# A change to a kernel

A Trainium2 kernel in raw Bass. Each change is traced through the code before it is run; then its result is given, and at the end why.

## The inputs

From the reference program:

~~~python
D_MODEL = 1024
BATCH = 1
SEQ = 512
DEPTH = 2
GRID_W = 64
CTX_LEN = 256
MIX_WIDTH = D_MODEL
NA_HEADS = 6
NA_HEAD_DIM = 64
NA_WIDTH = NA_HEADS * NA_HEAD_DIM
NA_WIN_H = 8
NA_WIN_W = 16
NA_QBLOCK = 16
NA_STRIP = NA_QBLOCK + NA_WIN_W
DIFF_HEADS = 4
DIFF_QK_DIM = 48
DIFF_V_DIM = 2 * DIFF_QK_DIM
DIFF_WIDTH = DIFF_HEADS * DIFF_V_DIM
DIFF_QBLOCK = 128
ROPE_BASE = 10000.0
CONV_WIDTH = MIX_WIDTH - NA_WIDTH - DIFF_WIDTH
CONV_TAPS = 31
COL_SPLITS = (NA_WIDTH, NA_WIDTH, DIFF_WIDTH, DIFF_WIDTH,
              NA_WIDTH, NA_WIDTH, DIFF_WIDTH, DIFF_WIDTH,
              CONV_WIDTH, CONV_WIDTH, CONV_WIDTH)
IN_COLS = 4 * NA_WIDTH + 4 * DIFF_WIDTH + 3 * CONV_WIDTH
EPS = 1e-6
NEG_INF = -1e30
CHUNK = 64
NORM_EPS = 1e-6
FFN_HALF = 0.5
D_FF = 2816
A_HEAD_DIM = 64
A_WIDTH = D_MODEL // 2
A_HEADS = A_WIDTH // A_HEAD_DIM
W_LORA = 64
A_LORA = 64
G_LORA = 128
GN_EPS = 64e-5
A_PROJ = 3 * A_WIDTH + W_LORA + A_LORA + G_LORA
B_WIDTH = D_MODEL // 2
B_BLOCKS = 8
def setup_inputs(seed=0):
    out = dict(first_inputs(seed))
    for name, value in second_inputs(seed + 1).items():
        if name != "x":
            out[name + "_2"] = value
    return out
def setup_inputs(seed=0):
    import zlib
    import numpy as np
    out = dict(_drawn_inputs(seed))
    spreads = {}
    factors = {'na_rpb': 8.0,
     'diff_lq1': 3.847,
     'diff_lk1': 3.18,
     'conv_b': 3.907,
     'conv_ln_b': 6.978,
     'l0_k_k_2': 34.151,
     'l0_k_a_2': 4.872,
     'l0_lnx_b_2': 5.23,
     'l0_gate_a_b_2': 8.0,
     'l0_gate_x_b_2': 8.0,
     'l0_ffn2_post_g_2': 3.397,
     'l1_ffn1_post_g_2': 3.596,
     'l1_ffn2_pre_g_2': 3.256,
     'l1_ffn2_post_g_2': 4.622,
     'l1_mix_post_g_2': 3.031}
    for name, (base, spread) in spreads.items():
        noise = np.random.default_rng([zlib.crc32(name.encode()), seed]).standard_normal(out[name].shape)
        drawn = base * np.exp(spread * noise) if base else spread * noise
        out[name] = __import__('jax').numpy.asarray(drawn.astype(out[name].dtype))
    for name, factor in factors.items():
        out[name] = (out[name] * factor).astype(out[name].dtype)
    return out
~~~

## The kernel

This version passes the check below. Parts that the changes do not touch are left out, as marked.

~~~python
import itertools
import math
from contextlib import ExitStack
import numpy as np
import concourse.bass as bass
from concourse import mybir
P = 128
D = 1024
DT = D // P
T = 512
TC = 256
TA = T + TC
# ... lines 13 to 55 left out
    at, out = 0, {}
# ... lines 57 to 105 left out
class Counts:
    def __init__(self, new):
        self.new, self.sems, self.count, self.value, self.final = new, {}, {}, {}, False
        self.latest = None
    def begin(self, final):
        self.count, self.final = {}, final
# ... lines 112 to 121 left out
    def at(self, *event):
        return self.value[event] if self.final else (None, 0)
    def last(self):
        return self.latest
class Quick:
    def __init__(self, e, final):
        self.e, self.final, self.reached, self.w = e, final, {}, 0
    def wait_ge(self, sem, value):
        if self.final and self.reached.get(id(sem), 0) < value:
            self.reached[id(sem)] = value
            self.e.wait_ge(sem, value)
# ... lines 133 to 140 left out
def build(nc, ins, out_dram):
# ... lines 142 to 145 left out
    ADD, SUB, MUL, MAX = ALU.add, ALU.subtract, ALU.mult, ALU.max
    ctx = ExitStack()
    with ctx:
# ... lines 149 to 151 left out
        sig, also, at, last = counts.sig, counts.also, counts.at, counts.last
# ... lines 153 to 164 left out
        psum = ctx.enter_context(nc.psum_tensor("banks", [P, 4096], f32))
        banks = [psum[:, 512 * i:512 * i + 512] for i in range(8)]
# ... lines 167 to 252 left out
        def rest_of_weights(q, e, n, more=None, dve=False):
            while q.w <= ahead(n, more):
                m = q.w
                q.w += 1
                if order[m][2] and dve == ("ffn" in order[m][0]):
                    hi, lo = split_bufs(m)
                    q.wait_ge(*at("weights hi", m))
                    e.tensor_tensor(lo, raw_of(m), hi.bitcast(f32), SUB).then_inc(
                        *sig("w_split_dve" if dve else "w_split", "weights", m))
                    also("raw free", m)
# ... lines 263 to 277 left out
        class Squares:
# ... lines 279 to 286 left out
            def square(self, q, e, s, j, src):
                w = src.shape[-1]
                c0 = self.spans[s][1][0]
                if self.on_pe:
                    i = self.order().index((s, j))
                    if i >= 2:
                        q.wait_ge(*at(*self.tag, "read", *self.order()[i - 2]))
                    e.activation(self.slot_at(i)[:, 0:w], src, ACT.Square).then_inc(
                        *sig("square", *self.tag, "square", s, j))
                    return
                if j == 0:
                    e.activation(self.acc[:, c0:c0 + w], src, ACT.Square).then_inc(*sig("square", *self.tag, "square", s, j))
                    return
                i = self.order().index((s, j))
                for s2, j2 in self.order()[max(i - 2, 0):i - 1]:
                    if j2 == DT - 1:
                        q.wait_ge(*at(*self.tag, "sum", s2))
                    elif j2:
                        q.wait_ge(*at(*self.tag, "added", s2, j2))
                e.activation(self.slot_at(i)[:, 0:w], src, ACT.Square).then_inc(*sig("square", *self.tag, "square", s, j))
# ... lines 307 to 310 left out
            def added(self, q, e, s, j):
                c0, c1 = self.spans[s][1]
                a = self.acc[:, c0:c1]
                q.wait_ge(*at(*self.tag, "square", s, j))
# ... lines 315 to 318 left out
            def pe(self, q, e, s):
                c0, c1 = self.spans[s][1]
                bank = banks[self.bank0 + s][:, 0:c1 - c0]
                if self.on_pe:
                    for j in range(DT):
                        q.wait_ge(*at(*self.tag, "square", s, j))
# ... lines 325 to 330 left out
                q.wait_ge(*at(*self.tag, "square", s, DT - 1))
# ... lines 332 to 341 left out
        class Norm:
            def __init__(self, tag, total, gain, shift, x_event, place, on_pe):
                self.tag, self.total, self.gain, self.shift, self.x_event = tag, total, gain, shift, x_event
                sq = [place.take(T) for _ in range(2)]
                self.squares = Squares((tag, "x"), total, sq, place.take(TA), place.take(TA), 4, on_pe)
# ... lines 347 to 351 left out
            def pe(self, q, e):
                for s in range(len(spans(self.total))):
                    self.squares.pe(q, e, s)
            def act_squares(self, q, e, first, lead):
                for s in range(len(spans(self.total))):
                    for i, j, c0, c1 in self.each(s):
                        q.wait_ge(*at(*self.x_event(s, j)))
                        self.squares.square(q, e, s, j, X(j, s))
                    if s == 0:
                        self.squares.root(q, e, s)
                        round_weights(q, e, first, lead - 1)
            def act(self, q, e):
                for s in range(len(spans(self.total))):
                    for i, j, c0, c1 in self.each(s):
# ... lines 366 to 368 left out
                        if i == 2:
                            self.squares.root(q, e, 1)
            def dve(self, q, e):
                for s in range(len(spans(self.total))):
                    q.wait_ge(*at(self.tag, "x", "rstd", s))
                    for i, j, c0, c1 in self.each(s):
# ... lines 375 to 377 left out
                        e.scalar_tensor_tensor(self.full[i % 3][:, 0:c1 - c0], X(j, s), self.gain(j, s),
                                               self.squares.rs[:, c0:c1], MUL, MUL).then_inc(
# ... lines 380 to 387 left out
                e.scalar_tensor_tensor(h_lo[:, j, c0:c1], self.full[i % 3][:, 0:c1 - c0], self.shift(j, s),
                                       h_hi[:, j, c0:c1].bitcast(f32), ADD, SUB).then_inc(
                    *sig("h_lo", self.tag, "lo", i))
            def pool(self, q, e, first, lead):
                if self.squares.on_pe:
                    return
                for s in range(len(spans(self.total))):
                    for j in range(1, DT - 1):
                        self.squares.added(q, e, s, j)
                    rest_of_weights(q, e, first, lead - 1)
            def last_ctx(self):
                return self.tag, "full", 2 * DT - 1
            def hi(self, k, c0, c1):
                return h_hi[:, k, c0:c1]
            def lo_of(self, k, c0, c1):
                return h_lo[:, k, c0:c1]
            def hi_ready(self, q, k, s):
                q.wait_ge(*at(self.tag, "hi", s * DT + k))
            def lo_ready(self, q, k, s):
                q.wait_ge(*at(self.tag, "lo", s * DT + k))
        class Unscaled:
            def __init__(self, tag, gain, x_event, place):
                self.tag, self.gain, self.x_event = tag, gain, x_event
                sq = [place.take(T) for _ in range(2)]
                self.squares = Squares((tag, "x"), T, sq, place.take(T), place.take(T), 4)
                self.rs = self.squares.rs
            def act(self, q, e, j):
                q.wait_ge(*at(*self.x_event(0, j)))
                e.activation(g_hi[:, j, :], X(j, 0), ACT.Identity, scale=self.gain(j)).then_inc(
                    *sig("h_hi", self.tag, "hi", j))
                self.squares.square(q, e, 0, j, X(j, 0))
            def dve(self, q, e, j):
                q.wait_ge(*at(self.tag, "hi", j))
                e.scalar_tensor_tensor(g_lo[:, j, :], X(j, 0), self.gain(j), g_hi[:, j, :].bitcast(f32), MUL,
                                       SUB).then_inc(*sig("h_lo", self.tag, "lo", j))
            def pool(self, q, e):
                for j in range(1, DT - 1):
                    self.squares.added(q, e, 0, j)
            def scaled(self, q):
                q.wait_ge(*at(self.tag, "x", "rstd", 0))
            def hi(self, k, c0, c1):
                return g_hi[:, k, c0:c1]
            def lo_of(self, k, c0, c1):
                return g_lo[:, k, c0:c1]
            def hi_ready(self, q, k, s):
                q.wait_ge(*at(self.tag, "hi", k))
            def lo_ready(self, q, k, s):
                q.wait_ge(*at(self.tag, "lo", k))
        class AddNormed:
            def __init__(self, tag, total, gain, y, place, place_rs=None):
                self.tag, self.total, self.gain, self.y = tag, total, gain, y
                sq = [place.take(T) for _ in range(2)]
                acc = place.take(total)
                self.squares = Squares((tag, "y"), total, sq, acc, (place_rs or place).take(total), 6)
            def act(self, q, e):
                for s in range(len(spans(self.total))):
                    self.squares.root(q, e, s)
            def dve(self, q, e, s, j):
                c0, c1 = spans(self.total)[s]
                x, y = X(j, s), self.y[:, j, c0:c1]
                q.wait_ge(*at(self.tag, "y", "rstd", s))
                e.scalar_tensor_tensor(y, y, self.gain(j, s), self.squares.rs[:, c0:c1], MUL, MUL).then_inc(
                    *sig("post_step", self.tag, "step", s, j))
                q.wait_ge(*last())
                e.tensor_tensor(x, x, y, ADD).then_inc(*sig("x_new", self.tag, "x", s, j))
        class Border:
            def __init__(self, add, norm):
                self.add, self.norm = add, norm
                self.tiles = [(s, j) for s in range(len(spans(add.total))) for j in range(DT)]
                self.unscaled = isinstance(norm, Unscaled)
            def act(self, q, e, after):
                first, lead = after.first, after.LEAD
                self.add.act(q, e)
                round_weights(q, e, first, lead - 1)
                if self.unscaled:
                    for j in range(DT):
                        self.norm.act(q, e, j)
                    round_weights(q, e, first + lead + 1, 0)
                    self.norm.squares.root(q, e, 0)
                else:
# ... lines 468 to 476 stand in the diff
                    self.norm.dve(q, e, DT - 1)
                    after.lead_dve(q, e)
                    rest_of_weights(q, e, after.first + after.LEAD + 1, 0, dve=True)
                else:
                    self.norm.dve(q, e)
            def pool(self, q, e, first, lead):
                rest_of_weights(q, e, first, lead - 1)
                if self.unscaled:
                    self.norm.pool(q, e)
                    rest_of_weights(q, e, first + lead + 1, 0)
        class Project:
            def __init__(self, names, width, norm, total):
                self.pieces = [piece_no[n] for n in names]
                self.width, self.norm, self.total = width, norm, total
                self.first = Groups.made
                self.behind = {}
                Groups.made += len(names) * len(spans(total))
            def group(self, m, s):
                return self.first + m * len(spans(self.total)) + s
            def bank(self, m, s):
                c0, c1 = spans(self.total)[s]
                return banks[self.group(m, s) % 4][0:self.width, 0:c1 - c0]
            def each(self):
                for m in range(len(self.pieces)):
                    for s, (c0, c1) in enumerate(spans(self.total)):
                        yield m, s, c0, c1, self.group(m, s), self.bank(m, s)
            def lead_pe(self, q, e, lead):
                for s, (c0, c1) in enumerate(spans(self.total)):
                    for k in range(DT):
                        o = slice(k * self.width, (k + 1) * self.width)
                        self.norm.hi_ready(q, k, s)
                        for m in range(lead):
                            w_hi, w_lo = split_weights(q, self.pieces[m])
                            if k == 0 and self.group(m, s) >= 4:
                                q.wait_ge(*at("evicted", self.group(m, s) - 4))
                            mm(e, self.bank(m, s), w_hi[:, o], self.norm.hi(k, c0, c1), k == 0, False)
                            mm(e, self.bank(m, s), w_lo[:, o], self.norm.hi(k, c0, c1), False, False)
                        self.norm.lo_ready(q, k, s)
                        for m in range(lead):
                            w_hi, w_lo = split_bufs(self.pieces[m])
                            t = mm(e, self.bank(m, s), w_hi[:, o], self.norm.lo_of(k, c0, c1), False, k == DT - 1)
                            if k == DT - 1:
                                t.then_inc(*sig("projected", "projected", self.group(m, s)))
                                also("weights used", self.pieces[m])
            def hi_first_pe(self, q, e, m):
                w_hi, w_lo = split_bufs(self.pieces[m])
                out, (c0, c1) = self.bank(m, 0), spans(self.total)[0]
                q.wait_ge(*at("weights hi", self.pieces[m]))
                q.wait_ge(*at("evicted", self.group(m, 0) - 4))
                for k in range(DT):
                    o = slice(k * self.width, (k + 1) * self.width)
                    mm(e, out, w_hi[:, o], self.norm.hi(k, c0, c1), k == 0, False)
                    mm(e, out, w_hi[:, o], self.norm.lo_of(k, c0, c1), False, False)
                q.wait_ge(*at("weights", self.pieces[m]))
                for k in range(DT):
                    o = slice(k * self.width, (k + 1) * self.width)
                    t = mm(e, out, w_lo[:, o], self.norm.hi(k, c0, c1), False, k == DT - 1)
                t.then_inc(*sig("projected", "projected", self.group(m, 0)))
                also("weights used", self.pieces[m])
            def pe(self, q, e, behind=None, lead=0):
                if lead:
                    self.lead_pe(q, e, lead)
                    for m in range(lead):
                        self.mod_pe(q, e, m)
                for m, s, c0, c1, u, out in self.each():
                    if m < lead:
                        continue
                    if lead and m == lead and isinstance(self.norm, Unscaled):
                        self.hi_first_pe(q, e, m)
                        self.norm.squares.pe(q, e, 0)
                        continue
                    w_hi, w_lo = split_weights(q, self.pieces[m])
                    if u >= 4:
                        q.wait_ge(*at("evicted", u - 4))
                    for k in range(DT):
                        self.norm.hi_ready(q, k, s)
                        self.norm.lo_ready(q, k, s)
                        o = slice(k * self.width, (k + 1) * self.width)
                        t = mm3(e, out, w_hi[:, o], w_lo[:, o], self.norm.hi(k, c0, c1), self.norm.lo_of(k, c0, c1),
                                k == 0, k == DT - 1)
                    t.then_inc(*sig("projected", "projected", u))
# ... lines 558 to 565 left out
        class ToTokens:
# ... lines 567 to 597 left out
            def act(self, q, e, by_columns=None):
                for i, (m, s, c0, c1, u, bank) in enumerate(self.groups):
                    round_weights(q, e, self.p.pieces[m])
                    q.wait_ge(*at("projected", u))
                    if i >= 2:
                        q.wait_ge(*at("turned", self.turns[i - 2][-1][0]))
                    out = self.ring[i % 2][0:self.p.width, 0:c1 - c0]
                    if by_columns is not None and s == 0:
                        out, bank = by_columns.by_columns(out), by_columns.by_rows(bank)
                    e.activation(out, bank, ACT.Copy).then_inc(*sig("evicted_act", "evicted", u))
            def dve_scaled(self, q, e):
                for i, (m, s, c0, c1, u, bank) in enumerate(self.groups):
                    q.wait_ge(*at("projected", u))
                    if i >= 2:
                        q.wait_ge(*at("turned", self.turns[i - 2][-1][0]))
                    e.tensor_tensor(self.ring[i % 2][0:self.p.width, 0:c1 - c0], bank, self.p.norm.rs, MUL).then_inc(
                        *sig("evicted_dve", "evicted", u))
                    if i:
                        self.copy(q, e, i - 1)
                self.copy(q, e, i)
            def copy(self, q, e, i):
                m, w = self.groups[i][0], self.p.width
                for t, where, tokens in self.turns[i]:
                    n = len(tokens)
                    q.wait_ge(*at("turned", t))
                    e.tensor_copy(self.v[:, where:where + n, m * w:(m + 1) * w],
                                  banks[4 + t % 2][:, 0:n * w].rearrange("p (q w) -> p q w", q=n)).then_inc(
                        *sig("turn_evicted_dve", "turn evicted", t))
            def dve(self, q, e, beside=None):
                for i in range(len(self.groups)):
                    self.copy(q, e, i)
                    if beside is not None:
                        beside(i)
            def pool(self, q, e):
                for n in self.p.pieces:
                    rest_of_weights(q, e, n)
        class ProjectOut:
            def __init__(self, tag, names_of, k_tiles, total, y, squares, ready, add=False, final=True, lead=()):
                self.tag, self.k_tiles, self.total, self.y, self.squares = tag, k_tiles, total, y, squares
                self.names = [[(piece_no[name, index], n_k) for name, index, n_k in names_of(m)] for m in range(DT)]
                self.ready, self.add, self.final, self.lead = ready, add, final, lead
                self.first = Groups.made
                Groups.made += DT * len(spans(total))
            def group(self, m, s):
                return self.first + m * len(spans(self.total)) + s
            def piece(self, m, k):
                for n, n_k in self.names[m]:
                    if k < n_k:
                        return n, k
                    k -= n_k
            def steps(self, q, e):
                steps = list(self.lead)
                steps += [(m, k) for m in range(DT) for k in range(len(self.k_tiles)) if (m, k) not in self.lead]
                groups, pieces = [m for m, k in steps], [self.piece(m, k)[0] for m, k in steps]
                for i, (m, k) in enumerate(steps):
                    n, kk = self.piece(m, k)
                    w_hi, w_lo = split_weights(q, n)
                    z_hi, z_lo = self.k_tiles[k]
                    r, w = z_hi.shape[0], slice(kk * P, (kk + 1) * P)
                    first, stop = m not in groups[:i], m not in groups[i + 1:]
                    for s, (c0, c1) in enumerate(spans(self.total)):
                        u = self.group(m, s)
                        if first and u >= 4:
                            q.wait_ge(*at("evicted", u - 4))
                        self.ready(q, k)
                        t = mm3(e, banks[u % 4][:, 0:c1 - c0], w_hi[0:r, w], w_lo[0:r, w], z_hi[:, c0:c1],
                                z_lo[:, c0:c1], first, stop)
                        if stop:
                            t.then_inc(*sig("projected", "projected", u))
                    if n not in pieces[i + 1:]:
                        if not stop:
                            t.then_inc(*sig("projected"))
                        also("weights used", n)
                    yield
            def pe(self, q, e, steps=None):
                for _ in steps or self.steps(q, e):
                    pass
                if self.final:
                    for s in range(len(spans(self.total))):
                        self.squares.pe(q, e, s)
            def dve(self, q, e):
                for m in range(DT):
                    for n, _ in self.names[m]:
                        rest_of_weights(q, e, n, dve=True)
                    for s, (c0, c1) in enumerate(spans(self.total)):
# ... lines 683 to 688 stand in the diff
                            e.tensor_copy(yy, b).then_inc(*sig("evicted_dve", "evicted", u))
            def act(self, q, e):
                for m in range(DT):
                    for n, _ in self.names[m]:
# ... lines 693 to 700 stand in the diff
                        rest_of_weights(q, e, n)
                    if self.final and 1 < m:
                        for s in range(len(spans(self.total))):
                            self.squares.added(q, e, s, m - 1)
            def finished(self):
                return "projected", self.group(DT - 1, len(spans(self.total)) - 1)
        class Split:
            def __init__(self, tag, tiles):
                self.tag, self.tiles = tag, tiles
            def hi(self, q, e, i):
                hi, lo, src = self.tiles[i]
                e.activation(hi, src, ACT.Copy).then_inc(*sig("z_hi", self.tag, "z hi", i))
            def act(self, q, e):
                for i in range(len(self.tiles)):
                    self.hi(q, e, i)
            def lo(self, q, e, name, i):
                hi, lo, src = self.tiles[i]
                q.wait_ge(*at(self.tag, "z hi", i))
                e.tensor_tensor(lo, src, hi.bitcast(f32), SUB).then_inc(*sig(name, self.tag, "z lo", i))
            def dve(self, q, e):
                for i in range(1, len(self.tiles), 2):
                    self.lo(q, e, "z_lo_dve", i)
            def pool(self, q, e):
                for i in range(0, len(self.tiles), 2):
                    self.lo(q, e, "z_lo_pool", i)
            def ready(self, q, k):
                q.wait_ge(*at(self.tag, "z hi", k))
                q.wait_ge(*at(self.tag, "z lo", k))
        class Ffn:
            LEAD = 4
            def __init__(self, name, f, x_event):
                self.name, self.f = name, f
                self.tag = name
                place = Area()
                n_half = FT // 2
                self.a_hi, self.a_lo = place.take(n_half, T, dtype=f32r), place.take(n_half, T, dtype=f32r)
                self.sg, self.a = ([place.take(T) for _ in range(2)] for _ in range(2))
                self.norm = Unscaled(name, lambda j: col(name + "_pre", j), x_event, Area(pre_at))
                self.add = AddNormed(name, T, lambda j, s: half_g[:, f, j:j + 1], y_sb, Area(post_at))
                self.halves = []
                for half in range(2):
                    project = Project([(name + "_w_in", half * FT + c) for c in range(FT)], P, self.norm, T)
                    out = ProjectOut(
                        name, lambda m, half=half: [(name + f"_w_out{half}", 2 * m, FFN_K[0]),
                                                    (name + f"_w_out{half}", 2 * m + 1, FFN_K[1])],
                        [(self.a_hi[:, k, :], self.a_lo[:, k, :]) for k in range(n_half)], T, y_sb, self.add.squares,
                        lambda q, k, half=half: q.wait_ge(*at(name, "a", half, k)), add=(half == 1), final=(half == 1))
                    self.halves.append((project, out))
                self.first = self.halves[0][0].pieces[0]
            def x_event(self, s, j):
                return self.tag, "x", s, j
            def lead_dve(self, q, e):
                for m, s, c0, c1, u, bank in itertools.islice(self.halves[0][0].each(), self.LEAD):
                    q.wait_ge(*at("projected", u))
                    e.tensor_copy((self.a if m % 2 else self.sg)[m // 2], bank).then_inc(
                        *sig("evicted_dve", "evicted", u))
            def pe(self, q, e):
                for half, (project, out) in enumerate(self.halves):
                    project.pe(q, e, lead=0 if half else self.LEAD)
                    out.pe(q, e)
            def act(self, q, e):
                for half, (project, out) in enumerate(self.halves):
                    for m, s, c0, c1, u, bank in project.each():
                        round_weights(q, e, project.pieces[m])
                        if m % 2:
                            j = m // 2
                            sg, a = self.sg[j % 2], self.a[j % 2]
                            q.wait_ge(*at(self.tag, "gate", half, j))
                            e.activation(sg, sg, ACT.Silu).then_inc(*sig("ffn_silu", self.tag, "silu", half, j))
                            q.wait_ge(*at(self.tag, "product", half, j))
                            if half and j == 0:
                                q.wait_ge(*at(*self.halves[0][1].finished()))
                            e.activation(self.a_hi[:, j, :], a, ACT.Copy).then_inc(*sig("a_hi", self.tag, "a hi", half, j))
                    if half:
                        e.preload_act_table_set("natural_log_exp_and_others")
                    out.act(q, e)
            def dve(self, q, e):
                for half, (project, out) in enumerate(self.halves):
                    self.norm.scaled(q)
                    for m, s, c0, c1, u, bank in project.each():
                        rest_of_weights(q, e, project.pieces[m], dve=True)
                        j = m // 2
                        sg, a = self.sg[j % 2], self.a[j % 2]
                        lead = not half and m < self.LEAD
                        q.wait_ge(*at("evicted" if lead else "projected", u))
# ... lines 786 to 808 left out
            def pool(self, q, e):
                for project, out in self.halves:
                    for n in project.pieces:
                        rest_of_weights(q, e, n)
                    out.pool(q, e)
        class Modulation:
# ... lines 815 to 829 left out
            def begin_pe(self, q, e, norm):
# ... lines 831 to 834 left out
                for k in range(DT):
# ... lines 836 to 839 left out
                    if k == 4:
                        norm.squares.pe(q, e, 0)
# ... lines 842 to 844 left out
                norm.squares.pe(q, e, 1)
# ... lines 846 to 924 left out
        class NaStage:
# ... lines 926 to 1013 left out
            def act(self, q, e):
                for m, s, c0, c1, u, bank in self.k_of.each():
                    round_weights(q, e, self.k_of.pieces[m])
                    q.wait_ge(*at("projected", u))
# ... lines 1018 to 1021 left out
                for m, s, c0, c1, u, bank in self.g_of.each():
                    round_weights(q, e, self.g_of.pieces[m])
                    q.wait_ge(*at("projected", u))
# ... lines 1025 to 1056 left out
            def dve(self, q, e):
# ... lines 1058 to 1060 left out
                for m, s, c0, c1, u, bank in self.q_of.each():
                    q.wait_ge(*at("projected", u))
# ... lines 1063 to 1133 left out
            def pool(self, q, e):
# ... lines 1135 to 1137 left out
                for project in (self.k_of, self.v_of.p, self.g_of, self.q_of):
                    for n in project.pieces:
                        rest_of_weights(q, e, n)
                self.fetch_bias(q, e, 2)
        class LateStage:
            def __init__(self, l, total, place, mix, norm, mod):
# ... lines 1144 to 1168 left out
                self.ln_at = {"mean": 1, "square": (1, 3), "sum": (2, 4), "root": (2, 4), "silu": 6} if two else {
                    "mean": 0, "square": (0,), "sum": (1,), "root": (1,), "silu": 2}
# ... lines 1171 to 1176 left out
            def conv_act(self, q, e):
                k = 0
                for project, m, piece, s, c0, c1, u, bank in self.conv_parts():
                    round_weights(q, e, project.pieces[piece])
                    if 2 <= m < 4:
                        q.wait_ge(*at("projected", u))
# ... lines 1183 to 1187 left out
                    if m >= 4:
                        q.wait_ge(*at("projected", u))
                        e.activation(self.mix[:, 3 + m, c0:c1], bank, ACT.Silu).then_inc(
                            *sig("evicted_act", "evicted", u))
            def conv_dve(self, q, e):
# ... lines 1193 to 1195 left out
                for project, m, piece, s, c0, c1, u, bank in self.conv_parts():
                    a, n = self.starts[c0], c1 - c0
                    if m < 2:
                        q.wait_ge(*at("projected", u))
# ... lines 1200 to 1214 left out
            def rot_pe(self, q, e, project, name, i, m, s):
                q.wait_ge(*at("evicted", project.group(m, s)))
# ... lines 1217 to 1234 left out
            def rope_act(self, q, e, project, name, dst):
# ... lines 1236 to 1241 left out
                for m, s, c0, c1, u, bank in project.each():
                    round_weights(q, e, project.pieces[m])
                    q.wait_ge(*at("projected", u))
# ... lines 1245 to 1262 left out
            def rope_pool(self, q, e, project, name, dst):
                for n in project.pieces:
                    rest_of_weights(q, e, n)
                    for i, m, s in self.rotated(project):
# ... lines 1267 to 1269 left out
                        q.wait_ge(*at("evicted", project.group(m, s)))
# ... lines 1271 to 1370 left out
            def act(self, q, e, out_piece, drain):
# ... lines 1372 to 1378 left out
                for g, (m, s, c0, c1, u, bank) in enumerate(self.g_of.each()):
                    round_weights(q, e, self.g_of.pieces[m])
                    q.wait_ge(*at("projected", u))
# ... lines 1382 to 1497 left out
            def pool(self, q, e, out_piece):
                for project in self.conv_of:
                    for n in project.pieces:
                        rest_of_weights(q, e, n)
# ... lines 1502 to 1504 left out
                for n in self.g_of.pieces + [out_piece]:
                    rest_of_weights(q, e, n)
# ... lines 1507 to 1513 left out
            def ln_pe(self, q, e, g):
                for s, c0, c1, w, a in self.ln_parts():
# ... lines 1516 to 1523 left out
                    if g == self.ln_at["sum"][s]:
                        q.wait_ge(*at(self.tag, "ln centred", s, 1))
                        for m in range(2):
                            q.wait_ge(*at(self.tag, "ln square", s, m))
                            mm(e, banks[4 + s][:, 0:w], ones, self.ln_squares(s, w)[m], m == 0, m == 1).then_inc(
                                *sig("ln_mm", self.tag, "ln sum", s, m))
            def ln_act(self, q, e, g):
                eps = const[:, CONSTS["eps"][0]:CONSTS["eps"][0] + 1]
                for s, c0, c1, w, a in self.ln_parts():
# ... lines 1533 to 1541 left out
                    if g == self.ln_at["square"][s]:
                        for m in range(2):
# ... lines 1544 to 1546 left out
                            e.activation(self.ln_squares(s, w)[m], self.y[:, m, a:a + w], ACT.Square).then_inc(
                                *sig("ln_act", self.tag, "ln square", s, m))
# ... lines 1549 to 1578 left out
        class FirstLayer:
            LAST, EARLY = 6, (0, 1, 2, 3, 4, 5, 7, 8)
            def __init__(self, l, total, x_event, mod):
# ... lines 1582 to 1601 left out
                self.add = AddNormed(self.tag, total, lambda j, s: gp[l][:, j, s:s + 1], y, Area(h_at), place)
# ... lines 1603 to 1606 left out
                self.out = ProjectOut(self.tag, lambda m: [(f"w_out{l}", 2 * m, W_OUT_K[0]),
                                                           (f"w_out{l}", 2 * m + 1, W_OUT_K[1])],
                                      z, total, y, self.add.squares, self.split.ready,
                                      lead=[(0, k) for k in self.EARLY] + [(1, k) for k in self.EARLY[:W_OUT_K[0]]])
                self.first, self.LEAD = self.na.k_of.pieces[0], 2
            def x_event(self, s, j):
                return self.tag, "x", s, j
            def begin_act(self, q, e):
                self.mod.begin_act(q, e)
                self.norm.act_squares(q, e, self.first, self.LEAD)
# ... lines 1617 to 1670 left out
        class OutOfMixer:
            def __init__(self, tag, w_name, z, parts, gain, lead):
                self.split = Split(tag, [(*part, tile) for part, tile in zip(parts, z)])
                self.add = AddNormed(tag, T, lambda j, s: col(gain, j), y_sb, Area(post_at))
                self.out = ProjectOut(tag, lambda m: [(w_name, m, 8)], parts, T, y_sb, self.add.squares, self.split.ready,
                                      lead=lead)
                self.first = piece_no[w_name, 0]
        class EvenMixer:
            RING = 6
            LEAD = 4
            NORM_AT = {1: "mean", 3: "var", 5: "gate"}
            def __init__(self, x_event):
# ... lines 1683 to 1715 left out
                squares = self.norm.squares
                self.side = [squares.sq[0], squares.sq[1], squares.acc, self.lo_t]
# ... lines 1718 to 1737 left out
                self.add = self.out.add
# ... lines 1739 to 1829 left out
            def pe(self, q, e):
                self.shifted.pe(q, e, lambda q, e, m, s: self.early_pe(q, e, m), lead=self.LEAD)
# ... lines 1832 to 1871 left out
            def early_pe(self, q, e, i):
# ... lines 1873 to 1881 left out
                if i == 11:
                    self.per_head(q, e, lambda p: self.side[p], (self.tag, "kk square"), "kk")
# ... lines 1884 to 2008 left out
            def norm_pe(self, q, e, c, name):
# ... lines 2010 to 2015 left out
                if name == "var":
                    q.wait_ge(*at(self.tag, "y square", c))
# ... lines 2018 to 2079 left out
            def lead_dve(self, q, e):
                for m, s, c0, c1, u, bank in itertools.islice(self.shifted.each(), self.LEAD):
                    q.wait_ge(*at("projected", u))
                    e.tensor_copy(self.pa[:, RW_ORDER[m], 1:T + 1], bank).then_inc(*sig("evicted_dve", "evicted", u))
            def early_act(self, q, e, i):
# ... lines 2085 to 2092 left out
                if i in (9, 10):
# ... lines 2094 to 2100 left out
                    for p in (0, 1) if i == 9 else (2, 3):
                        q.wait_ge(*at(self.tag, "kk raw", p))
                        e.activation(self.side[p], self.kk[:, p, :], ACT.Square).then_inc(
                            *sig("rwkv_step", self.tag, "kk square", p))
# ... lines 2105 to 2172 left out
            def square_act(self, q, e, c):
                q.wait_ge(*at(self.tag, "left", "mean", c))
                e.activation(self.in_pairs(self.rhs), self.y_of(c), ACT.Square).then_inc(
                    *sig("rwkv_step", self.tag, "y square", c))
# ... lines 2177 to 2184 left out
            def rglru_act(self, q, e):
                tm = self.pa[:, 13, 1:T + 1]
                for p in range(4):
# ... lines 2188 to 2211 left out
                    e.activation(tm, gb, ACT.Square).then_inc(*sig("rglru_act", self.tag, "gb square", p))
# ... lines 2213 to 2220 left out
            def dve(self, q, e):
                self.norm.scaled(q)
                for m, s, c0, c1, u, bank in self.shifted.each():
                    x = self.pa[:, RW_ORDER[m], 1:T + 1]
                    q.wait_ge(*at("evicted" if m < self.LEAD else "projected", u))
                    if m < self.LEAD:
# ... lines 2227 to 2234 left out
                for m, s, c0, c1, u, bank in self.plain.each():
                    q.wait_ge(*at("projected", u))
# ... lines 2237 to 2445 left out
            def rglru_dve(self, q, e):
                tm, xc, a_t, u_t = self.pa[:, 13, 1:T + 1], self.xc, self.a_t, self.u_t
                for p in range(4):
# ... lines 2449 to 2469 left out
                    e.tensor_tensor(xb, a_t, a_t, MUL).then_inc(*sig("rglru_dve", self.tag, "a square", p))
                    yield
                    q.wait_ge(*at(self.tag, "a square", p))
# ... lines 2473 to 2481 left out
                    q.wait_ge(*at(self.tag, "gb square", p))
# ... lines 2483 to 2493 left out
            def pool(self, q, e):
# ... lines 2495 to 2501 left out
                for m, s, c0, c1, u, bank in self.shifted.each():
                    rest_of_weights(q, e, self.shifted.pieces[m])
# ... lines 2504 to 2509 left out
                for i, n in enumerate(self.plain.pieces):
                    rest_of_weights(q, e, n)
# ... lines 2512 to 2520 left out
                for c in range(NCH):
# ... lines 2522 to 2537 left out
                    if c:
                        if c == 1:
                            rest_of_weights(q, e, self.out.first)
# ... lines 2541 to 2543 left out
        class StickBreaking:
            LEAD = 4
# ... lines 2546 to 2549 left out
            def __init__(self, x_event):
# ... lines 2551 to 2570 left out
                self.add = self.out.add
# ... lines 2572 to 2581 left out
            def pe(self, q, e):
                self.qk_of.pe(q, e, lead=self.LEAD)
# ... lines 2584 to 2663 left out
            def lead_dve(self, q, e):
                for m, s, c0, c1, u, bank in itertools.islice(self.qk_of.each(), self.LEAD):
                    q.wait_ge(*at("projected", u))
# ... lines 2667 to 2682 left out
            def dve(self, q, e):
                self.norm.scaled(q)
                for m, s, c0, c1, u, bank in self.qk_of.each():
                    x, scale = self.qk[:, m, :], HD ** -0.5 if m < 8 else 1.0
                    q.wait_ge(*at("evicted" if m < self.LEAD else "projected", u))
                    if m < self.LEAD:
# ... lines 2689 to 2744 left out
            def pool(self, q, e):
                for n in self.qk_of.pieces:
                    rest_of_weights(q, e, n)
                self.v_of.pool(q, e)
                rest_of_weights(q, e, self.out.first)
# ... lines 2750 to 2776 left out
        borders = [Border(a.add, b.norm) for a, b in zip(stages, stages[1:])]
        def sync_program(q, e):
# ... lines 2779 to 2783 left out
            for n in range(layer0.LEAD):
                fetch_weights(q, e, n)
            mod.fetch(q, e, range(6, DT))
            for n in range(len(order)):
                if n >= layer0.LEAD:
# ... lines 2789 to 2800 left out
        def vector_program(q, e):
# ... lines 2802 to 2808 left out
            for stage, border, after in zip(stages, borders + [None], stages[1:] + (None,)):
                stage.dve(q, e)
                if border is not None:
                    border.dve(q, e, after)
            for j in range(DT):
                ffn3.add.dve(q, e, 0, j)
        def scalar_program(q, e):
# ... lines 2816 to 2818 left out
            for stage, border, after in zip(stages, borders + [None], stages[1:] + (None,)):
                stage.act(q, e)
                if border is not None:
                    border.act(q, e, after)
            ffn3.add.act(q, e)
        def gpsimd_program(q, e):
            q.wait_ge(*at("const"))
            layer0.norm.pool(q, e, layer0.first, layer0.LEAD)
            for stage, border, after in zip(stages, borders + [None], stages[1:] + (None,)):
                stage.pool(q, e)
                if border is not None:
                    border.pool(q, e, after.first, after.LEAD)
# ... lines 2831 to 2854 left out
        at, n = CONSTS[name]
# ... lines 2856 to 2892 left out
    for i, (first, start) in enumerate(((0, 0), (16, 8), (48, 32))):
        q, k = (first + n)[:, None], (start + kn)[None, :]
        at = np.clip(q - WIN_W // 2, 0, GRID_W - WIN_W)
# ... lines 2896 to 2901 left out
    I = {k: np.asarray(v) for k, v in inp.items()}
# ... lines 2903 to 2907 left out
        at, n = COLUMNS[name]
# ... lines 2909 to 2924 left out
        for g, at in IN_PIECE.items():
# ... lines 2926 to 2978 left out
    at = 0
# ... lines 2980 to 2996 left out
~~~

## The check

Each version is built for the chip and then run in the instruction-level simulator with its race detector on. The run must end, and the outputs must be finite and agree with the reference within bounds. A version can fail by a data race, a semaphore race, a deadlock, NaN or inf, wrong values, a read of memory that it has not written, or a refusal by the build. The simulator fills memory that was never written with NaN and refuses most reads of bytes that still belong to an earlier tile. The race detector takes semaphore waits and drains, with what follows from them, as order. Queue order serves between TensorE's matmuls and transposes, except in the row-tile case below; on another engine it does not order a compute instruction's write after an earlier compute instruction's read, whatever the distance. It also counts as data races, when nothing orders them, two engines on one PSUM bank and 32-partition quadrant, reads included; two matmuls from different row tiles of one tiling mode into one bank and quadrant; and two Pool instructions in which different Q7 cores both read or both write the same 16 partitions, the cores being counted from each operand's start partition. A wait on an engine's compute instruction covers its earlier compute instructions. Most reads of SBUF or PSUM bytes last written under another tensor's name are refused, padding included.

## Change 1, to the kernel above

~~~diff
--- before.py
+++ after.py
@@ -468,9 +468,10 @@
                     self.norm.act_squares(q, e, first, lead)
                     self.norm.act(q, e)
             def dve(self, q, e, after):
-                rest_of_weights(q, e, after.first, after.LEAD - 1, dve=True)
                 for i, (s, j) in enumerate(self.tiles):
                     self.add.dve(q, e, s, j)
+                    if i == 0:
+                        rest_of_weights(q, e, after.first, after.LEAD - 1, dve=True)
                     if self.unscaled and j:
                         self.norm.dve(q, e, j - 1)
                 if self.unscaled:
@@ -683,6 +684,8 @@
                         u = self.group(m, s)
                         yy, b = self.y[:, m, c0:c1], banks[u % 4][:, 0:c1 - c0]
                         q.wait_ge(*at("projected", u))
+                        if self.final and m == DT - 1 and not self.add:
+                            q.wait_ge(*at(*self.squares.tag, "square", s, m))
                         if self.add:
                             e.tensor_tensor(yy, yy, b, ADD).then_inc(*sig("evicted_dve", "evicted", u))
                         else:
@@ -693,8 +696,13 @@
                         round_weights(q, e, n)
                     if self.final:
                         for s, (c0, c1) in enumerate(spans(self.total)):
-                            q.wait_ge(*at("evicted", self.group(m, s)))
-                            self.squares.square(q, e, s, m, self.y[:, m, c0:c1])
+                            u = self.group(m, s)
+                            if m == DT - 1 and not self.add:
+                                q.wait_ge(*at("projected", u))
+                                self.squares.square(q, e, s, m, banks[u % 4][:, 0:c1 - c0])
+                            else:
+                                q.wait_ge(*at("evicted", u))
+                                self.squares.square(q, e, s, m, self.y[:, m, c0:c1])
             def pool(self, q, e):
                 for m in range(DT):
                     for n, _ in self.names[m]:
~~~

### Trace

1. Hunks in order.
   - Border.dve: `rest_of_weights(..., dve=True)` moves from before the tile loop to just after the `add.dve` of tile 0. It touches the weight raw/hi/lo buffers and semaphore `w_split_dve`.
   - ProjectOut.dve: for m = 7, when `final` and not `add`, DVE also waits for the ACT square of that tile before `tensor_copy(yy, b)`. It touches bank u%4 and y[:,7].
   - ProjectOut.act: for that same tile ACT waits "projected" rather than "evicted" and squares `banks[u % 4][:, 0:c1 - c0]` rather than y[:,7]. Every other tile keeps its old wait and source.

2. Hunk 1, dependencies. Does the first add need anything that the moved loop produced? `add.dve` waits `"y", "rstd", s`, runs the step, waits `last()`, then adds into x. It touches y, rs, the gain and x, and no weight buffer. In the other direction, the loop needs `at("weights hi", m)`, set by ACT's `round_weights`. In Border.act that call stands after `self.add.act(q, e)`, the roots. So ACT reaches the roots first, and DVE can pass rstd 0 without any lo of the moved loop. Could ACT's rounding stall on a raw buffer that DVE has not freed? The loop that frees it now follows add 0, which needs only a root that ACT has already issued. No cycle forms.

3. Hunk 1, lost coverage. A waiter on x(0,0) used to cover the lo splits, since they stood earlier on DVE. Do the users of lo depend on that? Matmuls get their buffers through `split_weights(q, ...)`, whose body is left out; `hi_first_pe` shows the explicit pair "weights hi" and "weights". The splits raise `w_split_dve`, separate from `x_new` and `post_step`, and their order within it is unchanged. The lo write still comes after the "weights hi" wait. `last()` is read directly after the step's `sig`, so the moved instructions do not come between the two. With i == 0 as the condition, the loop runs once even with 16 tiles. At i = 0, j is 0, so no `norm.dve` is skipped or shifted.

4. Hunks 2 and 3, which stages. Ffn half 0 has `final=False` and half 1 has `add=True`, so neither takes the new branch. OutOfMixer and FirstLayer leave `add` False and `final` True, so both take it. `self.squares` is `self.add.squares`, a Squares whose `tag` is (tag, "y"). The key `(*tag, "square", s, m)` is exactly what `square` signals in every branch, so the event exists.

5. Operand legality. ACT may read PSUM, and the source is fp32, [128, c1-c0] with at most 512 columns, inside one bank. `w = src.shape[-1]` matches the width of the y slice. The bank holds the values that `tensor_copy` puts into y, so the squares do not change.

6. PSUM bank order. Take one span, m = 7, bank u%4. PE's stopping matmul raises "projected"; ACT waits for it and reads the bank; DVE waits for the square and then reads. The two reads are ordered, as needed because the Trainium skill's PSUM page counts read against read by two engines on one bank and quadrant as a collision. With two spans, (7,0) and (7,1) have consecutive u, so while DVE copies the first, ACT reads a different bank. The copy of m = 6 uses yet another bank. The next writer of the bank waits `at("evicted", u - 4)`, and that event is the DVE copy, which follows the square, so both readers are covered. `Squares.pe` uses bank 6+s for these adds, outside 0 to 3.

7. Deadlock in the reversed dependency. Formerly ACT waited for DVE; now DVE waits for ACT. Does the ACT square of m = 7 need a later DVE instruction? It needs "projected" of group 7, whose matmuls wait evicted u-4: m = 3 with one span, or m = 5 of the same s with two. Both precede it on DVE. In `square` it also waits for the slot user two positions back, through "added". Pool's m = 7 trip does `rest_of_weights` and then `added(s, 6)`, which waits on the square of m = 6, and that square waits on the evicted copy of m = 6. DVE issues that copy before its new wait. `order()` is left out, but the square calls keep their order. DVE's `rest_of_weights` for m = 7 precedes the new wait, and ACT's `round_weights` for m = 7 precedes the square. The chain is acyclic.

8. Removed wait: what did ACT's wait on evicted (s,7) give downstream? The old chain was copy y[:,7], square, PE sum, root, rstd, then the DVE step. The new chain starts at the square, so rstd no longer proves that the copy of y[:,7] has landed. `e.scalar_tensor_tensor(y, y, ...)` at j = 7 reads and rewrites that slice on DVE. The Trainium skill's VectorE page says that the pipeline drain does not make a same-engine read-after-write safe, so a semaphore wait is needed between them. Is there one? At (0,0) the step is followed by `q.wait_ge(*last())`, which waits on that step's own DVE increment. A wait on an engine's compute instruction covers its earlier compute instructions, hence the copies of (0,7) and (1,7), both before it in the DVE stream. Step (0,7) comes seven tiles later and (1,7) fifteen. Both are ordered.

9. Does the first step, before that wait, read anything uncovered? It reads y[:,0]. rstd comes from ACT, whose earlier squares for m = 0 to 6 still waited "evicted", so that copy is covered. It reads rs after the root. x(0,0) has no new writer.

10. Other users of the late y[:,7]. The printed ACT, PE and Pool code does not read that tile of y any more. ACT goes on to root and then, in an Unscaled border, waits x events that DVE raises after the step-0 wait, so anything behind those follows the copy. The square's slot writes keep their own waits inside `square`, and PE waits `"square", s, DT - 1` as before.

11. Semaphores. ACT gains a wait on "projected", which the printed code increments from PE only. DVE gains a wait on "square", raised by ACT in order. `Quick.wait_ge` drops only waits already satisfied on that queue. No increments are added or removed.

12. Weighing: no fault follows from the printed lines. The riskiest access is the step at j = 7 on y[:,7], which lost its cover through rstd; `q.wait_ge(*last())` after the first step closes it. The shared bank read is closed by DVE's wait on the square. Left-out callers in FirstLayer remain a small uncertainty. The forecast is a pass.

Verdict before the run: it passes the check (chance of passing: 89 in 100).

### Result

The version passed the check. It also gave the right result on a Trainium2 chip.

## Why change 1 passed

A near version failed with a data race:

~~~text
PsumBankConflict: PSUM bank conflict (core 0): Activation READ(banks) and the earlier DVE READ(banks) both use PSUM bank 0, partitions 0-31, and nothing orders them: the earlier instruction is DVE instruction #596 and engine Activation is only synchronized with DVE instructions through #595.
Prior Instruction I-18521 : DVE TensorCopy wait:S[s_projected]>=89 out=[dt.float32@area57_106_set+5376:[[6144, 128], [1, 512]]] in=[dt.float32@banks_set:[[4096, 128], [1, 512]]]  update:S[s_evicted_dve]++1
[cut]
~~~

From that version to this one:

~~~diff
--- before.py
+++ after.py
@@ -685,4 +685,6 @@
                         yy, b = self.y[:, m, c0:c1], banks[u % 4][:, 0:c1 - c0]
                         q.wait_ge(*at("projected", u))
+                        if self.final and m == DT - 1 and not self.add:
+                            q.wait_ge(*at(*self.squares.tag, "square", s, m))
                         if self.add:
                             e.tensor_tensor(yy, yy, b, ADD).then_inc(*sig("evicted_dve", "evicted", u))
~~~

The weak place is the last tile, m = 7, of a `ProjectOut` with `final` set and `add` off. ACT used to wait "evicted" and square y. It now waits "projected" and squares `banks[u % 4][:, 0:c1 - c0]`, the bank that DVE's `e.tensor_copy(yy, b)` reads after the same "projected" event. A shared producer orders neither reader against the other.

The line that orders them is `q.wait_ge(*at(*self.squares.tag, "square", s, m))` ahead of that copy. The next matmul into the bank waits "evicted", hence the copy, hence the square.

The near version differs only by lacking this wait. Its message names a DVE TensorCopy waiting `S[s_projected]>=89` and reading bank 0 as instruction #596, while ACT is synchronized only through #595. Its output offset 5376 is 7 × 768 in a row of 6144 = 8 × 768, which fits y[:,7], first span, with TA = 768. The ACT reader is likely the square; its instruction is cut.

The deciding rule is in the message and the Trainium skill's PSUM page: two engines on one bank and quadrant conflict, even read against read. The page says colliding reads on the chip mostly return wrong data; the near version on a chip is not run.

The trace in hindsight. Step 6 decided it: it names the shared bank, counts read against read as a collision, and has DVE's wait on the square order the pair; the near version fails exactly where that wait is missing. 

Recounted: u - 4 is m = 3 with one span and m = 5 with two; two spans give 16 tiles; step (0,7) is seven tiles after the first and (1,7) fifteen. In step 8, `q.wait_ge(*last())` waits on the step just signalled and covers the earlier copies.

Step 3 leaned on the left-out body of `split_weights`, step 7 on the left-out `order()`. The pass settles, for the checker, the doubt about left-out callers in FirstLayer.

To carry over. When an engine's read is moved from an SBUF copy back to the PSUM bank, check that a semaphore wait orders it against the copying engine's read of that bank. Check also that accesses once covered through the dropped wait keep another.
